# A change to a kernel

A Trainium2 kernel in Tile. Each change is traced through the code before it is run; then its result is given, and at the end why.

## The inputs

From the reference program:

~~~python
D_MODEL = 1024
BATCH = 1
SEQ = 1024
DEPTH = 1
N_MEM = 256
MIX_WIDTH = D_MODEL
ML_HEADS = 4
ML_WIDTH = MIX_WIDTH // 2
ML_HEAD_DIM = ML_WIDTH // ML_HEADS
ML_CHUNK = 64
ML_CONV = 4
SWA_HEAD_DIM = 64
SWA_WIDTH = MIX_WIDTH - ML_WIDTH
SWA_HEADS = SWA_WIDTH // SWA_HEAD_DIM
SWA_KV_HEADS = SWA_HEADS // 4
SWA_GROUP = SWA_HEADS // SWA_KV_HEADS
SWA_KV_WIDTH = SWA_KV_HEADS * SWA_HEAD_DIM
WINDOW = 128
BLOCK = 128
REL_BUCKETS = 32
REL_MAX_DIST = 128
XA_HEADS = 4
XA_HEAD_DIM = D_MODEL // XA_HEADS
D_FF = 256 * ((8 * D_MODEL // 3 + 255) // 256)
FFN_CONV = 3
ALPHA = (2.0 * DEPTH) ** 0.25
BETA = (8.0 * DEPTH) ** -0.25
EPS = 1e-5
IN_SPLITS = (2 * ML_WIDTH, 3 * ML_WIDTH, 4 * ML_WIDTH, 4 * ML_WIDTH + ML_HEADS, 4 * ML_WIDTH + 2 * ML_HEADS, 4 * ML_WIDTH + 2 * ML_HEADS + SWA_WIDTH, 4 * ML_WIDTH + 2 * ML_HEADS + SWA_WIDTH + SWA_KV_WIDTH)
N_IN = IN_SPLITS[-1] + SWA_KV_WIDTH
kernel_name = "hybrid_mlstm_swa_deepnorm_block"
f32 = jnp.float32
def setup_inputs(seed: int = 0) -> dict:
    key = jax.random.key(seed)
    ks = jax.random.split(key, 24)
    nrm = lambda k, shape, s: jax.random.normal(k, shape, f32) * s
    L = DEPTH
    return {
        'x': nrm(ks[0], (BATCH, SEQ, D_MODEL), 1.0),
        'mem': nrm(ks[1], (BATCH, N_MEM, D_MODEL), 1.0),
        'rel_bias': nrm(ks[2], (REL_BUCKETS, SWA_HEADS), 0.5),
        'w_in': nrm(ks[3], (L, D_MODEL, N_IN), D_MODEL ** -0.5),
        'ml_conv_w': nrm(ks[4], (L, ML_CONV, 2 * ML_WIDTH), ML_CONV ** -0.5),
        'ml_conv_b': nrm(ks[5], (L, 2 * ML_WIDTH), 0.02),
        'ml_i_bias': nrm(ks[6], (L, ML_HEADS), 0.1),
        'ml_f_bias': jnp.linspace(3.0, 6.0, ML_HEADS, dtype=f32)[None, :] + nrm(ks[7], (L, ML_HEADS), 0.1),
        'ml_norm_g': 1.0 + nrm(ks[8], (L, ML_WIDTH), 0.05),
        'swa_sinks': nrm(ks[9], (L, SWA_HEADS), 0.5),
        'w_out': nrm(ks[10], (L, MIX_WIDTH, D_MODEL), BETA * MIX_WIDTH ** -0.5),
        'ln1_g': 1.0 + nrm(ks[11], (L, D_MODEL), 0.05),
        'ln1_b': nrm(ks[12], (L, D_MODEL), 0.02),
        'xa_wq': nrm(ks[13], (L, D_MODEL, D_MODEL), D_MODEL ** -0.5),
        'xa_wkv': nrm(ks[14], (L, D_MODEL, 2 * D_MODEL), D_MODEL ** -0.5),
        'xa_wo': nrm(ks[15], (L, D_MODEL, D_MODEL), BETA * D_MODEL ** -0.5),
        'ln2_g': 1.0 + nrm(ks[16], (L, D_MODEL), 0.05),
        'ln2_b': nrm(ks[17], (L, D_MODEL), 0.02),
        'ffn_w_up': nrm(ks[18], (L, D_MODEL, 2 * D_FF), D_MODEL ** -0.5),
        'ffn_conv_w': nrm(ks[19], (L, FFN_CONV, 2 * D_FF), FFN_CONV ** -0.5),
        'ffn_conv_b': nrm(ks[20], (L, 2 * D_FF), 0.02),
        'ffn_w_down': nrm(ks[21], (L, D_FF, D_MODEL), BETA * D_FF ** -0.5),
        'ln3_g': 1.0 + nrm(ks[22], (L, D_MODEL), 0.05),
        'ln3_b': nrm(ks[23], (L, D_MODEL), 0.02),
    }
def setup_inputs(seed=0):
    import zlib
    import numpy as np
    out = dict(_drawn_inputs(seed))
    spreads = {}
    factors = {'ml_conv_b': 8.0,
     'ml_i_bias': 64.0,
     'ml_norm_g': 6.074,
     'swa_sinks': 23.755,
     'ln1_b': 2.748,
     'ln2_b': 2.716,
     'ffn_conv_b': 6.418,
     'ln3_b': 2.912,
     'rel_bias': 3.546}
    for name, (base, spread) in spreads.items():
        noise = np.random.default_rng([zlib.crc32(name.encode()), seed]).standard_normal(out[name].shape)
        drawn = base * np.exp(spread * noise) if base else spread * noise
        out[name] = __import__('jax').numpy.asarray(drawn.astype(out[name].dtype))
    for name, factor in factors.items():
        out[name] = (out[name] * factor).astype(out[name].dtype)
    return out
~~~

## The kernel

This version passes the check below. Parts that the changes do not touch are left out, as marked.

~~~python
from contextlib import ExitStack
import concourse.bass as bass
import concourse.tile as tile
from concourse import mybir
from concourse.masks import make_identity
from concourse._compat import with_exitstack
F32 = mybir.dt.float32
F32R = mybir.dt.float32r
BF16 = mybir.dt.bfloat16
AF = mybir.ActivationFunctionType
ALU = mybir.AluOpType
AX = mybir.AxisListType.X
PSUM = bass.MemoryType.PSUM
P = 128
S = 1024
D = 1024
KT = 8
NM = 256
DFF = 2816
NFT = DFF // P
ALPHA = 2.0 ** 0.25
EPS = 1e-5
NEG = -1.0e30
@with_exitstack
def decoder_layer_kernel(ctx, tc, t, out):
    nc = tc.nc
    MUL, ADD, SUB, MAX, MIN = ALU.mult, ALU.add, ALU.subtract, ALU.max, ALU.min
    const = ctx.enter_context(tc.tile_pool(name="const", bufs=1))
    order = ExitStack()
    if {mybir.EngineType.PE, mybir.EngineType.Activation, mybir.EngineType.DVE, mybir.EngineType.Pool, mybir.EngineType.SP} is None or {mybir.EngineType.PE, mybir.EngineType.Activation, mybir.EngineType.DVE, mybir.EngineType.Pool, mybir.EngineType.SP}:
        order.enter_context(tc.manual_schedule(engines={mybir.EngineType.PE, mybir.EngineType.Activation, mybir.EngineType.DVE, mybir.EngineType.Pool, mybir.EngineType.SP}))
    wp = ctx.enter_context(tc.tile_pool(name="wp", bufs=3))
    act = ctx.enter_context(tc.tile_pool(name="act", bufs=4))
    resp = ctx.enter_context(tc.tile_pool(name="resp", bufs=8))
    sm = ctx.enter_context(tc.tile_pool(name="sm", bufs=4))
    mx = ctx.enter_context(tc.tile_pool(name="mx", bufs=4, space=PSUM))
    stP = ExitStack()
    mo = stP.enter_context(tc.tile_pool(name="mo", bufs=4, space=PSUM))
    clock = [0.0]
    side = []
    def also(gen, first=0.0):
        side.append([gen, clock[0] + first])
        return side[-1]
    def step_of(task):
        try:
            task[1] = clock[0] + next(task[0])
        except StopIteration:
            side.remove(task)
    def tick(us):
        clock[0] += us
        for task in list(side):
            if clock[0] >= task[1]:
                step_of(task)
    def drain(*tasks):
        tasks = tasks or side
        while any(task in side for task in tasks):
            for task in list(tasks):
                if task in side:
                    step_of(task)
    def then(*gens):
        for g in gens:
            yield from g
    def hi_lo(hi, lo, src):
        nc.scalar.copy(hi, src)
        nc.vector.tensor_tensor(lo, in0=src, in1=hi.bitcast(F32), op=SUB)
    cols = lambda *p: [(p + (j,), "w") for j in range(4)]
    wsw = [(("w_cm", i), "w") for i in (4, 0, 1, 2, 3)]
    wqk = [(("w_cm", 5 + i), "w") for i in range(8)]
    plan = cols("w_ta") + wsw + wqk + cols("w_tv") + cols("w_to")
    plan += wsw + cols("w_to") + cols("w_ta") + wqk + cols("w_tv")
    w_out_l = cols("w_out", 0) + cols("w_out", 1)
    plan += w_out_l + cols("wv", 0) + cols("wv", 1) + w_out_l
    plan += [(("wk", i), "m" if i % 2 else "w") for i in range(KT)]
    for h in range(2):
        plan += [(("wq", i), "w") for i in range(KT)] + cols("wo", 0)
        plan += cols("wo", 1)[:3] + [(("wo", 1, 3), "x" if h else "w")]
    for i in range(NFT):
        plan += [(("w_up", 2 * i), "w"), (("w_up", 2 * i + 1), "w"),
                 (("w_down", i), "d" if i < NFT - 2 else "w")]
    pools = {"w": (wp, wp, "whi", "wlo")}
    raws, ready = {}, {}
    used, nraw, nsplit = [0], [0], [0]
    def dram(i):
        ap = t[plan[i][0][0]]
        for j in plan[i][0][1:]:
            ap = ap[j]
        return ap
    def load(n):
        while nraw[0] <= min(n, len(plan) - 1):
            r = nraw[0]
            pool = pools.get(plan[r][1], pools["w"])[0]
            raw = pool.tile([P, 1024], F32, tag="raw", name="raw")
            d = dram(r)
            w = d.shape[1]
            if len(d.shape) == 3:
                w *= d.shape[2]
                nc.sync.dma_start(raw[:, :w].rearrange("p (a b) -> p a b", a=d.shape[1]), d)
            else:
                nc.sync.dma_start(raw[:, :w], d)
            raws[r] = (raw[:, :w], d.shape)
            nraw[0] += 1
    def stage(n):
        while nsplit[0] <= min(n, len(plan) - 1):
            i = nsplit[0]
            load(i + 1)
            raw, shape = raws.pop(i)
            w = raw.shape[1]
            _, pool, th, tl = pools.get(plan[i][1], pools["w"])
            hi = pool.tile([P, 1024], F32R, tag=th, name=th)
            lo = pool.tile([P, 1024], F32R, tag=tl, name=tl)
            hi, lo = hi[:, :w], lo[:, :w]
            nc.scalar.copy(hi, raw)
            eng = nc.gpsimd if plan[i][0][0] in ("w_cm",) and (plan[i][0][0] != "w_cm" or plan[i][0][1] >= 5) else nc.vector
            eng.tensor_tensor(lo, in0=raw, in1=hi.bitcast(F32), op=SUB)
            if len(shape) == 3:
                hi, lo = [v.rearrange("p (a b) -> p a b", a=shape[1]) for v in (hi, lo)]
            ready[i] = (hi, lo)
            nsplit[0] += 1
    def weights(*key, ahead=1):
        i = used[0]
        assert plan[i][0] == key, (plan[i], key)
        used[0] += 1
        stage(i + ahead)
        return ready.pop(i)
    def mm3(ps, ahi, alo, bhi, blo, start, stop):
        nc.tensor.matmul(ps, lhsT=ahi, rhs=bhi, start=start, stop=False)
        nc.tensor.matmul(ps, lhsT=ahi, rhs=blo, start=False, stop=False)
        nc.tensor.matmul(ps, lhsT=alo, rhs=bhi, start=False, stop=stop)
    class Split:
        def __init__(self, pool, tag):
            self.t = [[pool.tile([P, 4, 512], F32R, tag=tag, name=f"a{tag}") for _ in range(2)] for _ in range(2)]
        def hi(self, k, c=slice(None)):
            return self.t[k // 4][0][:, k % 4, c]
        def lo(self, k, c=slice(None)):
            return self.t[k // 4][1][:, k % 4, c]
    class Pair:
        def __init__(self, hi, lo):
            self.h, self.l = hi, lo
        def hi(self, k, c=slice(None)):
            return self.h[:, k, c]
        def lo(self, k, c=slice(None)):
            return self.l[:, k, c]
    def proj_cm(ps, key, x, us=0.65):
        whi, wlo = weights(*key, ahead=2)
        for k in range(KT):
            mm3(ps, whi[:, k, :], wlo[:, k, :], x.hi(k), x.lo(k), k == 0, k == KT - 1)
            tick(us)
    def mm_tiles(n):
        return [mo.tile([P, 512], F32, tag="mo", name="ps") for _ in range(n)]
    def proj_tm(key, x, n, done, nt=4, before=None):
        pss = mm_tiles(nt)
        ws = {}
        us = 0.65 if n > 264 else 0.33
        a, b = range(0, nt // 2), range(nt // 2, nt)
        for j, tts in ((0, a), (1, a), (0, b), (1, b), (2, a), (2, b), (3, a), (3, b)):
            if before:
                before(j, tts is a)
            if j not in ws:
                ws[j] = weights(*key, j, ahead=2 if j != 1 else 0)
            elif (j, tts) == (1, b):
                stage(used[0] + 1)
            for tt in tts:
                for kk in range(2):
                    k, c = 2 * j + kk, slice(tt * P, (tt + 1) * P)
                    mm3(pss[tt][:, :n], x.hi(k, c), x.lo(k, c), ws[j][0][:, kk, :], ws[j][1][:, kk, :],
                        k == 0, k == KT - 1)
                    tick(us)
            if j == 3:
                for tt in tts:
                    done(tt, pss[tt])
    def layer_norm(y, ln, last=0):
        for _ in norm_steps(y, ln, last):
            pass
    def norm_steps(y, ln, last=0):
        st = sm.tile([P, 2, 6], F32, tag="st", name="st")
        for i in range(2):
            nc.vector.bn_stats(st[:, i, :], y[:, i * 512:(i + 1) * 512])
        mv = sm.tile([P, 2], F32, tag="mv", name="mv")
        nc.vector.bn_aggr(mv, st.rearrange("p a b -> p (a b)"))
        rs = sm.tile([P, 2], F32, tag="rs", name="rs")
        nc.gpsimd.tensor_tensor(rs[:, 1:2], in0=mv[:, 1:2], in1=eps_c, op=ADD)
        nc.gpsimd.tensor_tensor(rs[:, 0:1], in0=rs[:, 1:2], in1=mhalf[:, 0:1], op=ALU.pow)
        if last == 2:
            for i in range(2):
                v = slice(i * 512, (i + 1) * 512)
                nc.vector.scalar_tensor_tensor(y[:, v], in0=y[:, v], scalar=mv[:, 0:1], in1=ln[:, 0, v], op0=SUB, op1=MUL)
            for i in range(2):
                v = slice(i * 512, (i + 1) * 512)
                nc.vector.scalar_tensor_tensor(y[:, v], in0=y[:, v], scalar=rs[:, 0:1], in1=ln[:, 1, v], op0=MUL, op1=ADD)
                nc.sync.dma_start(out[7 * P:8 * P, v], y[:, v])
        else:
            nm = sm.tile([P, 1], F32, tag="lnm", name="lnm")
            nc.vector.tensor_scalar(nm, mv[:, 0:1], -1.0, None, MUL)
            nc.scalar.activation(y, y, AF.Identity, bias=nm, scale=1.0)
            yield 1.3
            nc.vector.scalar_tensor_tensor(y, in0=y, scalar=rs[:, 0:1], in1=ln[:, 0, :], op0=MUL, op1=MUL)
            nc.gpsimd.tensor_tensor(y, in0=y, in1=ln[:, 1, :], op=ADD)
    def channel_step(y, dst, tt, jj):
        ps = mx.tile([P, 512], F32, tag="mx", name="tps")
        for k in range(4):
            kk = jj * 4 + k
            nc.tensor.transpose(ps[:, k * P:(k + 1) * P], y[:, kk * P:(kk + 1) * P], ident)
        d = (slice(None), slice(None), slice(tt * P, (tt + 1) * P))
        hi_lo(dst.t[jj][0][d], dst.t[jj][1][d], ps.rearrange("p (k c) -> p k c", k=4))
    def channels(tiles, dst, us):
        for tt in range(4):
            for jj in range(2):
                channel_step(tiles[tt], dst, tt, jj)
                yield us
    def mixed(h, dst, us, first=0):
        for tt in range(first, 4):
            channel_step(h_tiles[4 * h + tt], dst, tt, 0)
            yield us
        for g in range(4):
            hi_lo(dst.hi(4 + g), dst.lo(4 + g), swT[h][g // 2][:, g % 2])
            yield us
    def norms(h, ln, us):
        for tt in range(4):
            yield from norm_steps(y_t[4 * h + tt], ln)
            yield us - 1.3
    def load_ln(i):
        ln = wp.tile([P, 2, D], F32, tag="ln", name="ln", bufs=1)
        nc.sync.dma_start(ln, t[f"ln{i}"])
        return ln
    stA = ExitStack()
    ca = stA.enter_context(tc.tile_pool(name="ca", bufs=1))
    da = stA.enter_context(tc.tile_pool(name="da", bufs=1))
    ta = stA.enter_context(tc.tile_pool(name="ta", bufs=2))
    dr = stA.enter_context(tc.tile_pool(name="dr", bufs=1, space=bass.MemoryType.DRAM))
    kk = [da.tile([P, 5 * P], F32R, name=f"kk{i}") for i in range(2)]
    klo = da.tile([P, 5 * P], F32R, name="klo")
    swv = [da.tile([P, 5, P], F32R, name=f"swv{i}") for i in range(2)]
    halo = da.tile([P, 8, 3], F32, name="halo")
    gat = da.tile([P, 2, 4, 2, 16], F32, name="gat")
    mcol = da.tile([P, 3], F32, name="mcol")
    Cst = da.tile([P, 4, 129], F32, name="Cst")
    h_tiles = [None] * 8
    va_t = [None] * 8
    swT = [None, None]
    y_t = [None] * 8
    def x_raws():
        return [resp.tile([P, 2, 512], F32, tag="res", name="xraw") for j in range(4)]
    def split_x(x, rs, j):
        d = (slice(None), slice(2 * (j % 2), 2 * (j % 2) + 2), slice(None))
        hi_lo(x.t[j // 2][0][d], x.t[j // 2][1][d], rs[j])
    def new_h(h):
        for a in range(2):
            two = resp.tile([P, 2, 512], F32, tag="res", name="ht")
            for b in range(2):
                h_tiles[4 * h + 2 * a + b] = two[:, b, :]
        swT[h] = [resp.tile([P, 2, 512], F32, tag="res", name="swT") for a in range(2)]
    def sw_put(swq, i, ps):
        ks = slice(P, 5 * P)
        for v in range(2):
            a, b = slice(v * 64, v * 64 + 64), slice(64 - v * 64, 128 - v * 64)
            if i < 4:
                nc.scalar.mul(swq[v][a, i, :], ps[a, :], 0.125)
                nc.vector.scalar_tensor_tensor(swq[v][b, i, :], in0=ps[a, :], scalar=0.125,
                                               in1=swq[v][a, i, :].bitcast(F32), op0=MUL, op1=SUB)
            else:
                nc.scalar.copy(kk[v][a, ks], ps[a, :])
                nc.scalar.copy(kk[v][b, ks], ps[a, :])
                nc.vector.tensor_tensor(klo[a, ks], in0=ps[a, :], in1=kk[v][a, ks].bitcast(F32), op=SUB)
    def sw_proj(h, x):
        swq = [da.tile([P, 4, 512], F32R, tag=f"swq{v}", name="swq") for v in range(2)]
        if h == 1:
            for z in (*kk, klo):
                nc.vector.tensor_copy(z[:, 0:P], z[:, 4 * P:5 * P].bitcast(F32))
        for i in (4, 0, 1, 2, 3):
            ps = mm_tiles(1)[0]
            proj_cm(ps, ("w_cm", i), x)
            sw_put(swq, i, ps)
        return swq
    def ta_put(h, tt, ps):
        va = da.tile([P, 4, 129], F32, tag="va", name="va", bufs=5)
        nc.gpsimd.memset(va[:, :, 128:129], 1.0)
        va_t[4 * h + tt] = va
        nc.scalar.copy(va[:, 0, 0:128], ps[:, 0:128])
        hi_lo(swv[0][:, tt + 1, :], swv[1][:, tt + 1, :], ps[:, 128:256])
        for d in range(2):
            nc.vector.tensor_copy(gat[:, :, tt, d, 0:4], ps[:, 256:264].rearrange("p (a b) -> p a b", a=2))
    def tm_a(h, x):
        for z in swv:
            nc.vector.tensor_copy(z[:, 0, :], z[:, 4, :].bitcast(F32))
        proj_tm(("w_ta",), x, 264, lambda tt, ps: ta_put(h, tt, ps))
# ... lines 286 to 288 left out
        pss = mm_tiles(4)
# ... lines 290 to 303 left out
        for tt in range(4):
            ta_put(0, tt, pss[tt])
        return x
    def tm_v(h, x, before=None):
        def done(tt, ps):
            nc.scalar.copy(va_t[4 * h + tt][:, 1:4, 0:128], ps[:, 0:384].rearrange("p (a b) -> p a b", a=3))
        proj_tm(("w_tv",), x, 384, done, before=before)
    def tm_o(h, x, before=None, after=None):
        def done(tt, ps):
            if tt == 2 and after:
                after()
            og = h_tiles[4 * h + tt]
            nc.scalar.activation(og, ps, AF.Tanh, scale=0.5)
            nc.vector.scalar_tensor_tensor(og, in0=og, scalar=1.0, in1=g2, op0=ADD, op1=MUL)
        proj_tm(("w_to",), x, 512, done, before=before)
    def qk_steps(i, ps, dst):
        xc = ta.tile([P, 515], F32, tag="xc", name="xc", bufs=1)
# ... lines 321 to 323 left out
        cv = ta.tile([P, 512], F32, tag="cv", name="cv", bufs=1)
# ... lines 325 to 330 left out
        th = ta.tile([P, 512], F32, tag="th", name="th", bufs=1)
        nc.scalar.activation(th, cv, AF.Tanh, scale=0.5)
        yield 0.65
        nc.vector.scalar_tensor_tensor(dst, in0=th, scalar=1.0, in1=cv, op0=ADD, op1=MUL)
    def qk_proj(h, x):
        qk = [da.tile([P, 4, 512], F32, tag=f"qk{i}", name="qk") for i in range(2)]
        for i in range(8):
            ps = mm_tiles(1)[0]
            proj_cm(ps, ("w_cm", 5 + i), x)
            also(qk_steps(i, ps, qk[i // 4][:, i % 4, :]))
            tick(0)
        return qk
    def swa_logits(h, tt, p, swq):
# ... lines 344 to 346 left out
        lg = mx.tile([P, 2, 256], F32, tag="mx", name="lg")
# ... lines 348 to 352 left out
        L = ta.tile([P, 2, 257], F32, tag="L", name="L", bufs=3)
        nc.gpsimd.tensor_copy(L[:, :, 256], nsnk[:, 2 * p:2 * p + 2])
        nm = sm.tile([P, 2], F32, tag="nm", name="nm")
        sums = sm.tile([P, 2], F32, tag="ssum", name="ssum")
# ... lines 357 to 362 left out
    def swa_exp(h, tt, p, kb, L, nm, sums):
        for b in range(2):
            Lv = L[:, b, kb * P:257]
            nc.scalar.activation(Lv, Lv, AF.Exp, bias=nm[:, b:b + 1], scale=-1.0, accum_out=sums[:, b:b + 1])
    def swa_norm(h, tt, p, kb, L, nm, sums):
        nc.vector.reciprocal(sums, sums)
        for b in range(2):
            Lv = L[:, b, kb * P:256]
            if b < 0:
                nc.scalar.mul(Lv, Lv, sums[:, b:b + 1])
            else:
                nc.vector.tensor_scalar(Lv, Lv, sums[:, b:b + 1], None, MUL)
        return h, tt, p, kb, L
    def swa_turn(h, tt, p, kb, L):
        tp = mx.tile([P, 2, 2, P], F32, tag="mx", name="tp")
        for m in range(kb, 2):
            for b in range(2):
                nc.tensor.transpose(tp[:, m, b, :], L[:, b, m * P:(m + 1) * P], ident)
        pt = [ta.tile([P, 2, 256], F32R, tag=f"pt{v}", name="pt", bufs=1) for v in range(2)]
        tv = tp.rearrange("p m a b -> p m (a b)")
        hi_lo(pt[0][:, kb:, :], pt[1][:, kb:, :], tv[:, kb:, :])
        return h, tt, p, kb, pt
    def swa_values(h, tt, p, kb, pt):
        pv = mx.tile([P, 2, P], F32, tag="mx", name="pv")
        pf = pv.rearrange("p a b -> p (a b)")
        for m in range(kb, 2):
            cc = tt + m
            mm3(pf, swv[0][:, cc, :], swv[1][:, cc, :], pt[0][:, m, :], pt[1][:, m, :], m == kb, m == 1)
        r = slice(64 * (p // 2), 64 * (p // 2) + 64)
        nc.scalar.copy(swT[h][p % 2][r, :, tt * P:(tt + 1) * P], pv[r])
# ... lines 393 to 408 left out
    KC = 0.25 * (P ** -0.5)
    def gates(h, res, us):
        ips = mx.tile([P, 512], F32, tag="mx", name="ips")
        nc.tensor.transpose(ips[:, 0:P], gat[:, 0].rearrange("p a b c -> p (a b c)"), ident)
        nc.tensor.transpose(ips[:, P:2 * P], gat[:, 1].rearrange("p a b c -> p (a b c)"), ident)
        it = ta.tile([P, P], F32, tag="g_i", name="it", bufs=1)
        ft = ta.tile([P, P], F32, tag="g_f", name="ft", bufs=1)
        nc.scalar.activation(it, ips[:, 0:P], AF.Identity, bias=gb[:, 0:1])
        nc.scalar.activation(ft, ips[:, P:2 * P], AF.Identity, bias=gb[:, 1:2])
        e = ta.tile([P, P], F32, tag="g_e", name="e", bufs=1)
        nc.scalar.activation(e, ft, AF.Abs)
        nc.scalar.activation(e, e, AF.Exp, scale=-1.0)
        nc.scalar.activation(e, e, AF.Ln, bias=1.0)
        yield us
        nc.vector.scalar_tensor_tensor(ft, in0=ft, scalar=0.0, in1=e, op0=MIN, op1=SUB)
        bc = ta.tile([P, P], F32, tag="g_b", name="bc", bufs=1)
        nc.vector.tensor_tensor_scan(bc, one_r, ft, 0.0, MUL, ADD)
        R = ta.tile([P, 4, P], F32, tag="g_R", name="R", bufs=1)
        nc.vector.tensor_tensor(R[:, 0, :], in0=it, in1=bc, op=SUB)
        cm = ta.tile([P, P], F32, tag="g_m", name="cm", bufs=1)
# ... lines 429 to 443 left out
        cps = mx.tile([P, 512], F32, tag="mx", name="cps")
        for q in range(4):
            nc.tensor.transpose(cps[:, q * P:(q + 1) * P], R[:, q, :], ident)
        col = ta.tile([P, 4, 4, 4], F32, tag="g_c", name="col", bufs=2)
# ... lines 448 to 450 left out
        for n, src in enumerate((cm, R[:, 1, :])):
            bd = ta.tile([P, 4, P], F32, tag="qw", name="bd", bufs=1)
            nc.vector.tensor_tensor(bd, in0=src.unsqueeze(1).to_broadcast([P, 4, P]),
                                    in1=delta[:, n, :].unsqueeze(2).to_broadcast([P, 4, P]), op=MUL)
            bs = ta.tile([P, 4, P], F32R, tag=f"bs{n}", name="bs", bufs=1)
# ... lines 456 to 461 left out
    def mlstm(h, qk, res, us):
        q, k = qk
        for tt in range(4):
# ... lines 465 to 468 left out
            bps = mx.tile([P, 4, P], F32, tag="mx", name="bps")
            nc.tensor.matmul(bps, lhsT=identb, rhs=maskb, start=True, stop=False)
            nc.tensor.matmul(bps, lhsT=selr[:, tt, :], rhs=bds[0], start=False, stop=True)
            E_ = ta.tile([P, 4, P], F32, tag="E", name="E_", bufs=1)
            for hd in range(4):
                nc.scalar.activation(E_[:, hd, :], bps[:, hd, :], AF.Exp, bias=col[:, 0, tt, hd:hd + 1], scale=1.0)
            sps = mx.tile([P, 4, P], F32, tag="mx", name="sps")
            for hd in range(4):
                nc.tensor.matmul(sps[:, hd, :], lhsT=k[:, hd, cs], rhs=q[:, hd, cs], start=True, stop=True)
            wps = mx.tile([P, 4, P], F32, tag="mx", name="wps")
            nc.tensor.matmul(wps, lhsT=selr[:, tt, :], rhs=bds[1], start=True, stop=True)
            qw = ta.tile([P, 4, P], F32, tag="qw", name="qw", bufs=1)
            nc.vector.tensor_tensor(qw, in0=wps, in1=q[:, :, cs], op=MUL)
            dec = sm.tile([P, 4], F32, tag="dec", name="dec")
            nc.vector.tensor_copy(dec, wps[:, :, 127])
            kps = mx.tile([P, 4, P], F32, tag="mx", name="kps")
            for hd in range(4):
                nc.tensor.transpose(kps[:, hd, :], k[:, hd, cs], ident)
            kw = ta.tile([P, 4, P], F32, tag="kw", name="kw", bufs=1)
# ... lines 488 to 490 left out
            hn = ta.tile([P, 4, P], F32, tag="hn", name="hn", bufs=1)
            nvs = []
            for a in range(2):
                np_ = mx.tile([P, 512], F32, tag="mx", name="np_")
# ... lines 495 to 501 left out
            for a in range(2) if c < 7 else ():
                kvp = mx.tile([P, 512], F32, tag="mx", name="kvp")
# ... lines 504 to 508 left out
            dn = sm.tile([P, 4], F32, tag="dn", name="dn")
            st = sm.tile([P, 4, 6], F32, tag="mst", name="mst")
            mv = sm.tile([P, 4, 2], F32, tag="mmv", name="mmv")
# ... lines 512 to 519 left out
            d2 = sm.tile([P, 4], F32, tag="d2", name="d2")
# ... lines 521 to 534 left out
    def load_res(h):
        for tt in range(4):
            c = 4 * h + tt
            y_t[c] = resp.tile([P, D], F32, tag="res", name="y")
            nc.sync.dma_start(y_t[c], t["x"][c * P:(c + 1) * P, :])
    def add_res(h, tt, ch, ps):
        yv = y_t[4 * h + tt][:, ch * 512:(ch + 1) * 512]
        nc.vector.scalar_tensor_tensor(yv, in0=yv, scalar=ALPHA, in1=ps, op0=MUL, op1=ADD)
    def out_cols(h, wname, x, ch, before=None):
        proj_tm((wname, ch), x, 512, lambda tt, ps: add_res(h, tt, ch, ps), before=before)
    ident = const.tile([P, P], F32, name="ident")
    nc.gpsimd.dma_start(ident, t["ident"])
    eps_c = const.tile([P, 1], F32, name="eps_c")
    nc.gpsimd.memset(eps_c, EPS)
    mhalf = const.tile([P, 4], F32, name="mhalf")
    nc.gpsimd.memset(mhalf, -0.5)
    rb = ta.tile([33, 8], F32, tag="rb", name="rb", bufs=1)
    nc.gpsimd.memset(rb, 1.0)
    nc.gpsimd.dma_start(rb[0:32, :], t["rel_bias"])
    oh = ta.tile([33, 384], F32, tag="xc", name="oh", bufs=1)
    nc.gpsimd.dma_start(oh, t["onehot"])
    gb = ca.tile([P, 2], F32, name="gb")
    nc.gpsimd.dma_start(gb, t["gate_b"])
    mlc = ca.tile([P, 8, 5], F32, name="mlc")
    nc.gpsimd.dma_start(mlc, t["ml_conv"])
    nsnk = ca.tile([P, 8], F32, name="nsnk")
    nc.gpsimd.dma_start(nsnk, t["sinks"])
    delta = ca.tile([P, 3, 4], F32, name="delta")
    nc.gpsimd.dma_start(delta, t["delta"])
    g2 = ca.tile([P, 512], F32, name="g2")
    selr = ca.tile([P, 4, P], F32R, name="selr")
# ... lines 566 to 568 left out
    one_r = ca.tile([P, P], F32, name="one_r")
    nc.gpsimd.memset(one_r, 1.0)
    identb = ca.tile([P, P], BF16, name="identb")
    nc.gpsimd.tensor_copy(identb, ident)
    maskb = ca.tile([P, 4, P], BF16, name="maskb")
# ... lines 574 to 576 left out
    btab = wp.tile([P, 8, 256], F32, tag="ln", name="btab", bufs=1)
    def bias_table():
        ups = mx.tile([P, 512], F32, tag="mx", name="ups")
        nc.tensor.matmul(ups[0:8, 0:384], lhsT=rb, rhs=oh, start=True, stop=True)
        ubs = ta.tile([8, 384], F32, tag="th", name="ubs", bufs=1)
        nc.scalar.copy(ubs, ups[0:8, 0:384])
        ud = dr.tile([8, P, 384], F32, name="ud")
# ... lines 584 to 589 left out
        selw = ta.tile([P, 512], F32, tag="kw", name="selw", bufs=1)
# ... lines 591 to 607 left out
    x1 = []
    def turn_x(j, first):
        if (j, first) == (2, True):
            x1.append(Split(act, "A"))
            for i in range(2):
                split_x(x1[0], rs1, i)
    def turn_rest():
        for i in range(2, 4):
            split_x(x1[0], rs1, i)
    tm_o(0, x, before=turn_x, after=turn_rest)
# ... lines 618 to 622 left out
    tm_o(1, x)
    drain()
    tm_a(1, x)
    also(gates(1, gt1, 5.0))
    s1 = also(swa(1, swq, 3.3), 1.0)
    qk = qk_proj(1, x)
    hT = []
    def turn_h(j, first):
        if (j, first) == (2, True):
            hT.append(Split(act, "A"))
            hT.append(also(mixed(0, hT[0], 1.9)))
    tm_v(1, x, before=turn_h)
    hT, task = hT
    load_res(0)
    also(mlstm(1, qk, gt1, 4.2), 3.0)
    out_cols(0, "w_out", hT, 0, before=lambda j, first: drain(task) if (j, first) == (2, True) else None)
    drain(s1)
    mraw = wp.tile([P, KT, NM], F32, tag="ln", name="mraw", bufs=1)
    nc.sync.dma_start(mraw, t["memT"])
    out_cols(0, "w_out", hT, 1)
    drain()
    stA.close()
    act2 = ctx.enter_context(tc.tile_pool(name="act2", bufs=8))
    fconv = act2.tile([P, 2 * NFT, 4], F32, name="fconv", bufs=1)
    nc.sync.dma_start(fconv, t["fconv"])
    stB = ExitStack()
    wm = stB.enter_context(tc.tile_pool(name="wm", bufs=2))
    pools["m"] = (wm, wm, "whi", "wlo")
    def b_pair(shape, name):
        return Pair(*[act2.tile(shape, F32R, tag="B", name=name) for _ in range(2)])
    mem = b_pair([P, KT, NM], "memT")
    hT = Split(act2, "B")
    for j in range(4):
        c = slice(2 * j, 2 * j + 2)
        hi_lo(mem.h[:, c, :], mem.l[:, c, :], mraw[:, c, :])
        if j < 2:
            channel_step(h_tiles[4 + j], hT, j, 0)
    ln = load_ln(1)
    also(mixed(1, hT, 2.4, 2))
    Vt = b_pair([P, 2, D], "Vt")
    for ch in range(2):
        def put(m, ps):
            ns = slice(ch * 512, (ch + 1) * 512)
            hi_lo(Vt.h[:, m, ns], Vt.l[:, m, ns], ps)
        proj_tm(("wv", ch), mem, 512, put, nt=2)
    drain()
    load_res(1)
    x1T = Split(act, "A")
    also(then(norms(0, ln, 4.5), channels(y_t[0:4], x1T, 2.0)), 1.0)
    for ch in range(2):
        out_cols(1, "w_out", hT, ch)
    drain()
    Kt = b_pair([P, KT, NM], "Kt")
    for i in range(0, KT, 2):
        pss = mm_tiles(2)
        for d in range(2):
            proj_cm(pss[d][:, 0:NM], ("wk", i + d), mem, 0.33)
            hi_lo(Kt.h[:, i + d, :], Kt.l[:, i + d, :], pss[d][:, 0:NM])
    drain()
    stB.close()
    tb = stB.enter_context(tc.tile_pool(name="tb", bufs=1))
    pools["x"] = (wp, tb, "whi", "wlo")
    also(norms(1, ln, 8.0), 2.0)
    def attend(hd, q2, oT, us):
        pT = tb.tile([P, 2, 2, 512], F32R, tag="pT", name="pT")
        prs = []
        for t2 in range(2):
            lg = mx.tile([P, 2, NM], F32, tag="mx", name="xl")
            for a in range(2):
                cs = slice((2 * t2 + a) * P, (2 * t2 + a + 1) * P)
                for d in range(2):
                    mm3(lg[:, a, :], q2[d][:, 0, cs], q2[d][:, 1, cs],
                        Kt.hi(2 * hd + d), Kt.lo(2 * hd + d), d == 0, d == 1)
            nm = sm.tile([P, 2], F32, tag="xnm", name="xnm")
            nc.vector.tensor_reduce(nm, lg, axis=AX, op=MAX, negate=True)
            nc.vector.tensor_scalar(nm, nm, 0.0625, None, MUL)
            pr = tb.tile([P, 2, NM], F32, tag="pr", name="pr", bufs=2)
            su = sm.tile([P, 2], F32, tag="xsu", name="xsu")
            for a in range(2):
                nc.scalar.activation(pr[:, a, :], lg[:, a, :], AF.Exp, bias=nm[:, a:a + 1], scale=0.0625,
                                     accum_out=su[:, a:a + 1])
            prs.append(pr)
            yield 0.65
            nc.vector.reciprocal(su, su)
# ... lines 707 to 709 left out
        for t2 in range(2):
            tp = mx.tile([P, 2, 2, P], F32, tag="mx", name="xtp")
            for m in range(2):
                for a in range(2):
                    nc.tensor.transpose(tp[:, m, a, :], prs[t2][:, a, m * P:(m + 1) * P], ident)
            cs = slice(t2 * 256, t2 * 256 + 256)
            hi_lo(pT[:, 0, :, cs], pT[:, 1, :, cs], tp.rearrange("p m a b -> p m (a b)"))
            yield us
        for d in range(2):
            kt = 2 * hd + d
            vs = slice(kt * P, (kt + 1) * P)
            ps = mx.tile([P, 512], F32, tag="mx", name="xo")
            for m in range(2):
                mm3(ps, Vt.hi(m, vs), Vt.lo(m, vs), pT[:, 0, m, :], pT[:, 1, m, :], m == 0, m == 1)
            hi_lo(oT.hi(kt), oT.lo(kt), ps)
            yield us
    def queries(xT):
        oT = Split(act2, "B")
        for hd in range(4):
            q2 = []
            for d in range(2):
                ps = mm_tiles(1)[0]
                proj_cm(ps, ("wq", 2 * hd + d), xT)
                q = tb.tile([P, 2, 512], F32R, tag="q2", name="q2", bufs=3)
                hi_lo(q[:, 0, :], q[:, 1, :], ps)
                q2.append(q)
            also(attend(hd, q2, oT, 1.5), 0.7)
        return oT
    def settle(j, first):
        if (j, first) == (3, True):
            drain()
    oT = queries(x1T)
    out_cols(0, "wo", oT, 0, before=settle)
    ln = load_ln(2)
    x1T = Split(act, "A")
    also(channels(y_t[4:8], x1T, 2.0))
    out_cols(0, "wo", oT, 1)
    drain()
    also(norms(0, ln, 8.0), 1.0)
    oT = queries(x1T)
    out_cols(1, "wo", oT, 0, before=settle)
    x2T = [Split(act, "A"), None]
    also(channels(y_t[0:4], x2T[0], 1.5))
    def last_cols():
        pss = mm_tiles(4)
        ws = []
        for tt in range(4):
            for j in range(4):
                if tt == 0:
                    ws.append(weights("wo", 1, j, ahead=2 if j < 2 else 0))
                if tt == 3 and j in (1, 2):
                    stage(used[0] + j - 1)
                for kk in range(2):
                    k, c = 2 * j + kk, slice(tt * P, (tt + 1) * P)
                    mm3(pss[tt], oT.hi(k, c), oT.lo(k, c), ws[j][0][:, kk, :], ws[j][1][:, kk, :], k == 0, k == KT - 1)
                    tick(0.65)
            add_res(1, tt, 1, pss[tt])
            if tt == 0:
                x2T[1] = Split(act2, "B")
            also(iter_channels(tt))
            tick(0)
    def iter_channels(tt):
        yield from norm_steps(y_t[4 + tt], ln)
        yield 6.5
        for jj in range(2):
            channel_step(y_t[4 + tt], x2T[1], tt, jj)
            yield 0.6
    last_cols()
    order.close()
    stP.close()
    mm = ctx.enter_context(tc.tile_pool(name="mm", bufs=2, space=PSUM))
    stB.close()
    tf = ctx.enter_context(tc.tile_pool(name="tf", bufs=2))
    dwp = ctx.enter_context(tc.tile_pool(name="dwp", bufs=2))
    pools["d"] = (wp, dwp, "dhi", "dlo")
    ln = load_ln(3)
    def up_half(w, ps2, h):
        for k in range(KT):
            mm3(ps2[:, h, :], w[0][:, k, :], w[1][:, k, :], x2T[h].hi(k), x2T[h].lo(k), k == 0, k == KT - 1)
            tick(0.65)
    def up_conv(i, ps2):
        ps = ps2.rearrange("p a b -> p (a b)")
        u = tf.tile([P, S], F32, tag="u%d" % (i % 2), name="u")
        nc.scalar.activation(u, ps, AF.Identity, bias=fconv[:, i, 3:4], scale=fconv[:, i, 2:3])
        nc.vector.scalar_tensor_tensor(u[:, 1:S], in0=ps[:, 0:S - 1], scalar=fconv[:, i, 1:2],
                                       in1=u[:, 1:S], op0=MUL, op1=ADD)
        nc.vector.scalar_tensor_tensor(u[:, 2:S], in0=ps[:, 0:S - 2], scalar=fconv[:, i, 0:1],
                                       in1=u[:, 2:S], op0=MUL, op1=ADD)
        return u
    NG = NFT // 2
    done = []
    def up_pair(i):
        us, started = [], []
        if i == 0:
            for v in range(2):
                w = weights("w_up", v)
                ps2 = mm.tile([P, 2, 512], F32, tag="mm", name="ups_")
                up_half(w, ps2, 0)
                started.append((w, ps2))
            drain()
        for v in range(2):
            if i:
                w = weights("w_up", 2 * i + v)
                ps2 = mm.tile([P, 2, 512], F32, tag="mm", name="ups_")
                up_half(w, ps2, 0)
            else:
                w, ps2 = started[v]
            up_half(w, ps2, 1)
            us.append(up_conv(2 * i + v, ps2))
            if v == 0:
                nc.scalar.activation(us[0], us[0], AF.Gelu_apprx_tanh)
        ug, uv = us
        nc.gpsimd.tensor_tensor(ug, in0=ug, in1=uv, op=MUL)
        a = act2.tile([P, 2, S], F32R, tag="B", name="ag")
        hi_lo(a[:, 0, :], a[:, 1, :], ug)
        dhi, dlo = weights("w_down", i)
        return a[:, 0, :], a[:, 1, :], dhi, dlo
    def down_group(pairs, first, last):
        n = len(pairs)
        for c in range(8):
            cs = slice(c * P, (c + 1) * P)
            for ch in range(2):
                ns = slice(ch * 512, (ch + 1) * 512)
                ps = mx.tile([P, 512], F32, tag="mx", name="dps")
                for i, (ah, al, dhi, dlo) in enumerate(pairs):
                    mm3(ps, ah[:, cs], al[:, cs], dhi[:, ns], dlo[:, ns], i == 0, i == n - 1)
                yv = y_t[c][:, ns]
                if first:
                    nc.vector.scalar_tensor_tensor(yv, in0=yv, scalar=ALPHA, in1=ps, op0=MUL, op1=ADD)
                else:
                    nc.vector.tensor_tensor(yv, in0=ps, in1=yv, op=ADD)
            if last:
                layer_norm(y_t[c], ln, 2 if c == 7 else 0)
                if c < 7:
                    nc.sync.dma_start(out[cs, :], y_t[c])
    prev = None
    for g in range(NG):
        cur = [up_pair(2 * g), up_pair(2 * g + 1)]
        if prev is not None and g < NG - 1:
            down_group(prev, g == 1, False)
            prev = cur
        elif prev is None:
            prev = cur
    down_group(prev + cur, False, True)
_OUT = ((1024, 1024), "float32")
def _layout(inp):
    import numpy as np
    a = {k: np.asarray(v) for k, v in inp.items()}
    def cm(w):
        n = w.shape[1] // 128
        return w.reshape(8, 128, n, 128).transpose(2, 1, 0, 3)
    def tm(w):
        return w.reshape(4, 2, 128, w.shape[1]).transpose(0, 2, 1, 3)
    def tm2(w):
        return np.stack([tm(w[:, :512]), tm(w[:, 512:])])
    def rows(v):
        return np.broadcast_to(v, (128, v.shape[-1]))
    r = {}
    x = a["x"][0]
# ... lines 869 to 921 left out
def kernel(**inputs):
# ... lines 923 to 928 left out
    for name, a in arrays.items():
        feed[f"in_{name}"] = a
        t[name] = nc.dram_tensor(f"in_{name}", a.shape, mybir.dt.from_np(a.dtype), kind="ExternalInput").ap()
    out = nc.dram_tensor("out_0", _OUT[0], F32, kind="ExternalOutput").ap()
# ... lines 933 to 937 left out
~~~

## The check

Each version is built for the chip and then run in the instruction-level simulator with its race detector on. The run must end, and the outputs must be finite and agree with the reference within bounds. A version can fail by a data race, a semaphore race, a deadlock, NaN or inf, wrong values, a read of memory that it has not written, or a refusal by the build. The simulator fills memory that was never written with NaN and refuses most reads of bytes that still belong to an earlier tile. Tile gives a tile its slot at its first write; tiles of one tag take their slots in the order in which the code first writes them, while other ready work may be reordered; a deadlock over slots is found when the kernel is built. The race detector takes semaphore waits and drains, with what follows from them, as order. Queue order serves between TensorE's matmuls and transposes, except in the row-tile case below; on another engine it does not order a compute instruction's write after an earlier compute instruction's read, whatever the distance. It also counts as data races, when nothing orders them, two engines on one PSUM bank and 32-partition quadrant, reads included; two matmuls from different row tiles of one tiling mode into one bank and quadrant; and two Pool instructions in which different Q7 cores both read or both write the same 16 partitions, the cores being counted from each operand's start partition. A wait on an engine's compute instruction covers its earlier compute instructions. Most reads of SBUF or PSUM bytes last written under another tensor's name are refused, padding included.

## Change 1, to the kernel above

~~~diff
--- before.py
+++ after.py
@@ -26,9 +26,7 @@
     nc = tc.nc
     MUL, ADD, SUB, MAX, MIN = ALU.mult, ALU.add, ALU.subtract, ALU.max, ALU.min
     const = ctx.enter_context(tc.tile_pool(name="const", bufs=1))
-    order = ExitStack()
-    if {mybir.EngineType.PE, mybir.EngineType.Activation, mybir.EngineType.DVE, mybir.EngineType.Pool, mybir.EngineType.SP} is None or {mybir.EngineType.PE, mybir.EngineType.Activation, mybir.EngineType.DVE, mybir.EngineType.Pool, mybir.EngineType.SP}:
-        order.enter_context(tc.manual_schedule(engines={mybir.EngineType.PE, mybir.EngineType.Activation, mybir.EngineType.DVE, mybir.EngineType.Pool, mybir.EngineType.SP}))
+    ctx.enter_context(tc.manual_schedule())
     wp = ctx.enter_context(tc.tile_pool(name="wp", bufs=3))
     act = ctx.enter_context(tc.tile_pool(name="act", bufs=4))
     resp = ctx.enter_context(tc.tile_pool(name="resp", bufs=8))
@@ -75,8 +73,10 @@
         plan += [(("wq", i), "w") for i in range(KT)] + cols("wo", 0)
         plan += cols("wo", 1)[:3] + [(("wo", 1, 3), "x" if h else "w")]
     for i in range(NFT):
-        plan += [(("w_up", 2 * i), "w"), (("w_up", 2 * i + 1), "w"),
-                 (("w_down", i), "d" if i < NFT - 2 else "w")]
+        plan += [(("w_up", 2 * i), "w"), (("w_up", 2 * i + 1), "w")]
+        if i > 1:
+            plan += [(("w_down", i - 2), "d")]
+    plan += [(("w_down", i), "w") for i in (NFT - 2, NFT - 1)]
     pools = {"w": (wp, wp, "whi", "wlo")}
     raws, ready = {}, {}
     used, nraw, nsplit = [0], [0], [0]
@@ -171,10 +171,12 @@
     def layer_norm(y, ln, last=0):
         for _ in norm_steps(y, ln, last):
             pass
-    def norm_steps(y, ln, last=0):
-        st = sm.tile([P, 2, 6], F32, tag="st", name="st")
-        for i in range(2):
-            nc.vector.bn_stats(st[:, i, :], y[:, i * 512:(i + 1) * 512])
+    def norm_steps(y, ln, last=0, nb=0.65):
+        st = sm.tile([P, 3, 6], F32, tag="st", name="st")
+        cuts = (0, 512, 768, 1024) if last == 2 and 0 else (0, 512, 1024)
+        for i, (a, b) in enumerate(zip(cuts, cuts[1:])):
+            nc.vector.bn_stats(st[:, i, :], y[:, a:b])
+        st = st[:, :len(cuts) - 1, :]
         mv = sm.tile([P, 2], F32, tag="mv", name="mv")
         nc.vector.bn_aggr(mv, st.rearrange("p a b -> p (a b)"))
         rs = sm.tile([P, 2], F32, tag="rs", name="rs")
@@ -191,6 +193,7 @@
         else:
             nm = sm.tile([P, 1], F32, tag="lnm", name="lnm")
             nc.vector.tensor_scalar(nm, mv[:, 0:1], -1.0, None, MUL)
+            yield nb
             nc.scalar.activation(y, y, AF.Identity, bias=nm, scale=1.0)
             yield 1.3
             nc.vector.scalar_tensor_tensor(y, in0=y, scalar=rs[:, 0:1], in1=ln[:, 0, :], op0=MUL, op1=MUL)
@@ -217,7 +220,7 @@
     def norms(h, ln, us):
         for tt in range(4):
             yield from norm_steps(y_t[4 * h + tt], ln)
-            yield us - 1.3
+            yield us - 1.3 - 0.65
     def load_ln(i):
         ln = wp.tile([P, 2, D], F32, tag="ln", name="ln", bufs=1)
         nc.sync.dma_start(ln, t[f"ln{i}"])
@@ -657,7 +660,6 @@
         hi_lo(mem.h[:, c, :], mem.l[:, c, :], mraw[:, c, :])
         if j < 2:
             channel_step(h_tiles[4 + j], hT, j, 0)
-    ln = load_ln(1)
     also(mixed(1, hT, 2.4, 2))
     Vt = b_pair([P, 2, D], "Vt")
     for ch in range(2):
@@ -665,10 +667,12 @@
             ns = slice(ch * 512, (ch + 1) * 512)
             hi_lo(Vt.h[:, m, ns], Vt.l[:, m, ns], ps)
         proj_tm(("wv", ch), mem, 512, put, nt=2)
+        if ch == 0:
+            ln = load_ln(1)
     drain()
     load_res(1)
     x1T = Split(act, "A")
-    also(then(norms(0, ln, 4.5), channels(y_t[0:4], x1T, 2.0)), 1.0)
+    also(then(norms(0, ln, 5.5), channels(y_t[0:4], x1T, 1.8)), 1.0)
     for ch in range(2):
         out_cols(1, "w_out", hT, ch)
     drain()
@@ -742,7 +746,7 @@
     out_cols(0, "wo", oT, 0, before=settle)
     ln = load_ln(2)
     x1T = Split(act, "A")
-    also(channels(y_t[4:8], x1T, 2.0))
+    also(channels(y_t[4:8], x1T, 1.8))
     out_cols(0, "wo", oT, 1)
     drain()
     also(norms(0, ln, 8.0), 1.0)
@@ -766,16 +770,15 @@
             add_res(1, tt, 1, pss[tt])
             if tt == 0:
                 x2T[1] = Split(act2, "B")
-            also(iter_channels(tt))
+            also(iter_channels(tt, 1.95))
             tick(0)
-    def iter_channels(tt):
-        yield from norm_steps(y_t[4 + tt], ln)
+    def iter_channels(tt, us):
+        yield from norm_steps(y_t[4 + tt], ln, 0, us)
         yield 6.5
         for jj in range(2):
             channel_step(y_t[4 + tt], x2T[1], tt, jj)
             yield 0.6
     last_cols()
-    order.close()
     stP.close()
     mm = ctx.enter_context(tc.tile_pool(name="mm", bufs=2, space=PSUM))
     stB.close()
@@ -787,70 +790,112 @@
         for k in range(KT):
             mm3(ps2[:, h, :], w[0][:, k, :], w[1][:, k, :], x2T[h].hi(k), x2T[h].lo(k), k == 0, k == KT - 1)
             tick(0.65)
-    def up_conv(i, ps2):
+    def up_conv_half(i, ps2, u, h):
+        o = 512 * h
         ps = ps2.rearrange("p a b -> p (a b)")
-        u = tf.tile([P, S], F32, tag="u%d" % (i % 2), name="u")
+        nc.scalar.activation(u[:, o:o + 512], ps[:, o:o + 512], AF.Identity, bias=fconv[:, i, 3:4],
+                             scale=fconv[:, i, 2:3])
+        for d in (1, 2):
+            a = max(o, d)
+            nc.vector.scalar_tensor_tensor(u[:, a:o + 512], in0=ps[:, a - d:o + 512 - d], scalar=fconv[:, i, 2 - d:3 - d],
+                                           in1=u[:, a:o + 512], op0=MUL, op1=ADD)
+    def last_value(i, w, ps2, ug, a):
+        uv = tf.tile([P, S], F32, tag="u1", name="u")
+        for h in range(2):
+            up_half(w, ps2, h)
+            up_conv_half(i, ps2, uv, h)
+            c = slice(512 * h, 512 * h + 512)
+            nc.vector.tensor_tensor(ug[:, c], in0=ug[:, c], in1=uv[:, c], op=MUL)
+            hi_lo(a[:, 0, c], a[:, 1, c], ug[:, c])
+    def conv_steps(i, ps2, u):
+        ps = ps2.rearrange("p a b -> p (a b)")
         nc.scalar.activation(u, ps, AF.Identity, bias=fconv[:, i, 3:4], scale=fconv[:, i, 2:3])
-        nc.vector.scalar_tensor_tensor(u[:, 1:S], in0=ps[:, 0:S - 1], scalar=fconv[:, i, 1:2],
-                                       in1=u[:, 1:S], op0=MUL, op1=ADD)
-        nc.vector.scalar_tensor_tensor(u[:, 2:S], in0=ps[:, 0:S - 2], scalar=fconv[:, i, 0:1],
-                                       in1=u[:, 2:S], op0=MUL, op1=ADD)
-        return u
-    NG = NFT // 2
-    done = []
+        yield 1.3
+        for d in (1, 2):
+            nc.vector.scalar_tensor_tensor(u[:, d:S], in0=ps[:, 0:S - d], scalar=fconv[:, i, 2 - d:3 - d],
+                                           in1=u[:, d:S], op0=MUL, op1=ADD)
+        yield 3.9
+    def gate_steps(i, ps2, u):
+        yield from conv_steps(i, ps2, u)
+        nc.scalar.activation(u, u, AF.Gelu_apprx_tanh)
+    def value_steps(i, ps2, u, ug, a):
+        yield from conv_steps(i, ps2, u)
+        nc.gpsimd.tensor_tensor(ug, in0=ug, in1=u, op=MUL)
+        yield 2.6
+        nc.scalar.copy(a[:, 0, :], ug)
+        yield 1.3
+        nc.vector.tensor_tensor(a[:, 1, :], in0=ug, in1=a[:, 0, :].bitcast(F32), op=SUB)
     def up_pair(i):
-        us, started = [], []
+        w = [None, None]
+        pss = [None, None]
+        us = [None, None]
+        a = act2.tile([P, 2, S], F32R, tag="B", name="ag")
+        def half(v, h):
+            if h == 0:
+                w[v] = weights("w_up", 2 * i + v, ahead=2)
+                pss[v] = mm.tile([P, 2, 512], F32, tag="mm", name="ups_")
+            up_half(w[v], pss[v], h)
+        def rest(v):
+            us[v] = tf.tile([P, S], F32, tag=f"u{v}", name="u")
+            also(value_steps(2 * i + 1, pss[1], us[1], us[0], a) if v else gate_steps(2 * i, pss[0], us[0]))
+            tick(0)
         if i == 0:
+            half(0, 0)
+            half(1, 0)
+            drain()
             for v in range(2):
-                w = weights("w_up", v)
-                ps2 = mm.tile([P, 2, 512], F32, tag="mm", name="ups_")
-                up_half(w, ps2, 0)
-                started.append((w, ps2))
-            drain()
-        for v in range(2):
-            if i:
-                w = weights("w_up", 2 * i + v)
-                ps2 = mm.tile([P, 2, 512], F32, tag="mm", name="ups_")
-                up_half(w, ps2, 0)
-            else:
-                w, ps2 = started[v]
-            up_half(w, ps2, 1)
-            us.append(up_conv(2 * i + v, ps2))
-            if v == 0:
-                nc.scalar.activation(us[0], us[0], AF.Gelu_apprx_tanh)
-        ug, uv = us
-        nc.gpsimd.tensor_tensor(ug, in0=ug, in1=uv, op=MUL)
-        a = act2.tile([P, 2, S], F32R, tag="B", name="ag")
-        hi_lo(a[:, 0, :], a[:, 1, :], ug)
-        dhi, dlo = weights("w_down", i)
-        return a[:, 0, :], a[:, 1, :], dhi, dlo
+                half(v, 1)
+                rest(v)
+            return a
+        half(0, 0)
+        half(0, 1)
+        rest(0)
+        if i < NFT - 1:
+            half(1, 0)
+            half(1, 1)
+            rest(1)
+        else:
+            w = weights("w_up", 2 * i + 1, ahead=2)
+            ps2 = mm.tile([P, 2, 512], F32, tag="mm", name="ups_")
+            last_value(2 * i + 1, w, ps2, us[0], a)
+        return a
     def down_group(pairs, first, last):
         n = len(pairs)
         for c in range(8):
             cs = slice(c * P, (c + 1) * P)
             for ch in range(2):
-                ns = slice(ch * 512, (ch + 1) * 512)
                 ps = mx.tile([P, 512], F32, tag="mx", name="dps")
-                for i, (ah, al, dhi, dlo) in enumerate(pairs):
-                    mm3(ps, ah[:, cs], al[:, cs], dhi[:, ns], dlo[:, ns], i == 0, i == n - 1)
-                yv = y_t[c][:, ns]
-                if first:
-                    nc.vector.scalar_tensor_tensor(yv, in0=yv, scalar=ALPHA, in1=ps, op0=MUL, op1=ADD)
+                for b in range(2) if last and c == 7 and ch == 1 else (None,):
+                    v = slice(ch * 512, (ch + 1) * 512) if b is None else slice(512 + 256 * b, 768 + 256 * b)
+                    w = slice(0, 512) if b is None else slice(256 * b, 256 * b + 256)
+                    for i, (a, (dhi, dlo)) in enumerate(pairs):
+                        mm3(ps[:, w], a[:, 0, cs], a[:, 1, cs], dhi[:, v], dlo[:, v], i == 0, i == n - 1)
+                        tick(0.65 if b is None else 0.33)
+                    yv = y_t[c][:, v]
+                    if first:
+                        nc.vector.scalar_tensor_tensor(yv, in0=yv, scalar=ALPHA, in1=ps[:, w], op0=MUL, op1=ADD)
+                    else:
+                        nc.vector.tensor_tensor(yv, in0=ps[:, w], in1=yv, op=ADD)
+            if last:
+                if c == 7:
+                    drain()
+                    layer_norm(y_t[c], ln, 2)
                 else:
-                    nc.vector.tensor_tensor(yv, in0=ps, in1=yv, op=ADD)
-            if last:
-                layer_norm(y_t[c], ln, 2 if c == 7 else 0)
-                if c < 7:
-                    nc.sync.dma_start(out[cs, :], y_t[c])
-    prev = None
-    for g in range(NG):
-        cur = [up_pair(2 * g), up_pair(2 * g + 1)]
-        if prev is not None and g < NG - 1:
-            down_group(prev, g == 1, False)
-            prev = cur
-        elif prev is None:
-            prev = cur
-    down_group(prev + cur, False, True)
+                    also(last_norm(c))
+                    tick(0)
+    def last_norm(c):
+        yield from norm_steps(y_t[c], ln, 0, 1.3)
+        nc.sync.dma_start(out[c * P:(c + 1) * P, :], y_t[c])
+    acts, downs = [], []
+    for i in range(NFT):
+        acts.append(up_pair(i))
+        if i > 1:
+            downs.append(weights("w_down", i - 2, ahead=2 if i < NFT - 1 else 1))
+        if i % 2 and 1 < i < NFT - 1:
+            down_group([(acts[j], downs[j]) for j in (i - 3, i - 2)], i == 3, False)
+    downs += [weights("w_down", NFT - 2, ahead=1), weights("w_down", NFT - 1, ahead=0)]
+    drain()
+    down_group([(acts[j], downs[j]) for j in range(NFT - 4, NFT)], False, True)
 _OUT = ((1024, 1024), "float32")
 def _layout(inp):
     import numpy as np
~~~

### Trace

1. Hunks in order.
   - `manual_schedule()` takes no engine list and lasts for the whole kernel, because `order.close()` is gone.
   - `plan` puts `w_down(i-2)` after `w_up(2i+1)` from i = 2 on, tagged "d"; w_down 20 and 21 come last, tagged "w".
   - `norm_steps`: `st` becomes [P,3,6] and is sliced back to 2; there is a new `yield nb`. `norms` subtracts 0.65.
   - `load_ln(1)` moves after the first `wv` half; several waits in us change.
   - `iter_channels` gets `us`.
   - FFN: new `up_conv_half`, `last_value`, `conv_steps`, `gate_steps`, `value_steps`; `up_pair` calls `weights(..., ahead=2)`; `down_group` takes pairs and splits the last column block; there is a new `last_norm` and a new main loop. Tags touched: whi, wlo, raw (wp, 3 slots each), dhi, dlo (dwp, 2), "B" (8), mm (2), mx (4), u0/u1 (2).

2. `plan` against use. Use order is up0, up1, up2, up3, up4, up5, down0, up6, up7, down1, and so on. The loop calls `up_pair(i)` and then `weights("w_down", i - 2)` for i > 1, and the plan has the same order. At i = 21: up42, up43, down19, then down20, down21. The assert `plan[i][0] == key` holds throughout.

3. `st`: `cuts = ... if last == 2 and 0 else (0, 512, 1024)` always takes three cuts, so two `bn_stats` fill rows 0 and 1. `st[:, :2, :]` then goes to `bn_aggr`; row 2 is never read. Closed by the slice line.

4. `load_ln(1)`: tag "ln" has one slot, held before by `mraw`. `mraw` is read by the four `hi_lo` calls earlier in the code, and the DMA comes after them. `norms(0, ln, ...)` is registered after the load. No stale name.

5. dhi/dlo, 2 slots. down0 is staged by `weights(up4, ahead=2)`, down1 by `weights(up6, ahead=2)`, and both are read in `down_group` at i = 3. `weights(down1, ahead=2)` at i = 3 stages up8 and up9 only. down2 is staged at i = 4 by up8's call, after `down_group(0,1)`. Middle: at i = 11 `down_group` reads 8 and 9, and down10 is staged at i = 12. Last: down18 at i = 20, down19 at i = 21, after the group (16,17) of i = 19. The two slots suffice.

6. "B", 8 slots: `x2T[1]` holds four, leaving four for `ag`. At i = 3 acts 0 to 3 are live; act 4's first write is in `value_steps` of i = 4, after `down_group(0,1)`. The final group reads 18 to 21, four tiles. Fits.

7. mm, 2 slots. At i = 0 both are taken. At i = 1 `half(0,0)` rewrites slot 0; the readers in `conv_steps` were issued at 0 and 1.3 us after `rest(0)`, and `half(1,1)` ticks 5.2 us in between. So the readers come first in the code.

8. whi/wlo, 3 slots, the steady trip. At i = 4: `weights(up8, ahead=2)` has up8, up9 and down2 staged. `weights(up9)` then stages up10, a third "w" tile, with up8's reads already issued. `weights(down2, ahead=2)` stages up11, which takes up8's slot after its last read. Fits.

9. whi/wlo, the first trip, which has a different order: `half(0, 0)`, `half(1, 0)`, `drain()`, then for each v `half(v, 1)`. Entry state: in `last_cols` at tt = 3, `stage(used[0] + j - 1)` stages up0 (j = 1, the slot of wo 1,0) and up1 (j = 2, the slot of wo 1,1). (wo 1,3) lies in `tb`, tag "x", for the second half; (wo 1,2) holds the third slot until its last matmul.
   - `half(0,0)`: `weights(up0, ahead=2)` stages up2 into the third slot. Live: up0, up1, up2, all three slots.
   - `half(1,0)`: `weights(up1, ahead=2)` calls `stage(index of up3)`. `plan` puts up3 directly after up2 (w_down starts only with i = 2), tagged "w". So a fourth whi tile and a fourth wlo tile are made, and their first writes `nc.scalar.copy(hi, raw)` and the subtraction on `nc.vector` are issued here.
   - The slot due is up0's. Is up0 finished? No: `half(0, 1)` still calls `up_half(w[0], pss[0], 1)`, later in the code. The earlier version called `weights("w_up", v)` with ahead=1, which stopped at up2.

10. Does that later reader depend on the blocked copy? `up_half(w[0], ..., 1)` reads `x2T[1]`, written by `channel_step` in `iter_channels`, through `hi_lo`: `nc.scalar.copy` and `nc.vector.tensor_tensor`. When are the last of these issued? `iter_channels(3, 1.95)` starts at clock T with `tick(0)`. Its steps fall at about T+1.95 (the Identity activation), T+3.25 (scale and bias), and about T+9.75 and T+10.4 (the two channel steps). `half(0,0)` ticks 8 x 0.65 = 5.2 us, so up3's staging stands at T+5.2, ahead of tile 3's channel steps. Those come in `half(1,0)`'s ticks or in `drain()`.
    So the ACT order is: copy into up3's hi, then the copies that fill `x2T[1]` for tt = 3. PE's order: `half(1,0)`, the transposes, then `half(0,1)`.
    The cycle: ACT's up3 copy waits for the release of up0's slot; the release waits for `half(0,1)`'s matmuls; those wait for tile 3's copies in `x2T[1]`; those sit behind the up3 copy on ACT. The Trainium skill's PSUM page gives ScalarE and VectorE strict FIFO queues, so the later copy cannot pass. DVE has the same knot through wlo.

11. Could the scheduler move the up3 copy back? `manual_schedule()` now covers this section too. The earlier code listed the engines explicitly, and the new call without a list replaces it; read as all engines, ACT keeps code order. Were ACT and DVE free to be reordered, the copy and the subtraction could be deferred and the cycle would vanish. That reading is the only way out. The older `proj_tm` shows the same limit being respected: `ahead=2 if j != 1 else 0`, with `stage(used[0] + 1)` only at `(1, b)`, after tile j = 0's last use.

12. The rest, briefly. `down_group` for c = 7, ch = 1 uses two column halves of one `dps` tile one after the other; the first half's group is complete before the second's `start`, so the cleared bits do no harm, and Tile orders the DVE read against PE within the tile. `last_norm` issues its store after the steps that write `y_t[c]`. `value_steps` uses `nc.gpsimd` on SBUF operands only. `last_value` computes half 0 before half 1, and half 1's shifted reads `a - d` touch bank 0 data that is already written. No fault found there.

13. Weighing: the one fault is the fourth whi/wlo tile at the first pair, with a slot release that depends on work queued behind its first write. It does not depend on timing, and a slot cycle is found when the kernel is built. The forecast is a deadlock; the remaining doubt is whether an argument-less `manual_schedule()` fixes ACT's and DVE's order.

Verdict before the run: it deadlocks (chance of passing: 8 in 100).

### Result

The version deadlocked.

~~~text
DeadlockException: Deadlock detected!
Tile whi_7020 (needed by I-7022, InstTensorCopy from kernel.py::112) is waiting for a slot of tag 'whi' (without tag= or offset=, a tile's tag is its name) of pool 'wp' (bufs=3); all of that tag's slots are held by whi_6914, whi_6927, whi_6972.
Tile raw_7195 (needed by I-7196, InstDMACopy from kernel.py::99) is waiting for a slot of tag 'raw' (without tag= or offset=, a tile's tag is its name) of pool 'wp' (bufs=3); all of that tag's slots are held by raw_6970, raw_7018, raw_7132.
If the tiles on a line above must be live at the same time, raise bufs= for their tag or give some of them another tag.
  line 978, in kernel: with tile.TileContext(nc) as tc:
~~~

## Trying a fix

Step 9 found this fault, and step 10 its cycle: whi_7020 is likely up3, and the holders whi_6914, whi_6927 and whi_6972 up0, up1 and up2. raw_7195 is only queued behind it. The repair must stage up3 after `half(0, 1)` and `half(1, 1)`.

~~~diff
--- before.py
+++ after.py
@@ -833,5 +833,5 @@
         def half(v, h):
             if h == 0:
-                w[v] = weights("w_up", 2 * i + v, ahead=2)
+                w[v] = weights("w_up", 2 * i + v, ahead=2 if i or not v else 1)
                 pss[v] = mm.tile([P, 2, 512], F32, tag="mm", name="ups_")
             up_half(w[v], pss[v], h)
~~~

At i = 0 the second call now stops at up2, so three whi and three wlo tiles are live. At i = 1, up3 and up4 are staged after the last reads of up0 and up1 in code order; from there the steady trip of step 8 holds. Raw has three slots, which is enough at that point. The remaining risk is a race or an order fault in the new generators that the deadlock hid, such as the GELU step before `last_value`. Chance of passing: 88 in 100.

The patched version passed the check.

The run confirms that up1's call with ahead=1 at i = 0 removes the deadlock, and none of the new generators failed the check; the patched version was not run on a chip. The patch cures the fault and gives up splitting up3 during the first pair. The try's "must stage up3 after `half(0, 1)` and `half(1, 1)`" is too strict: up0's last reads, in `half(0, 1)`, need only what is issued up to `drain()`, so by the rule below up3 could be staged from there on; that placing was not run.

## Why change 1 failed

The deciding rule is from the code and the setting: `whi` and `wlo` have three slots each in `wp`, and tiles take them by first writes in code order. On an engine that keeps code order, a first write must not stand ahead of work that the last reader of its slot needs. Before the change `plan` put w_down 0, tagged "d", right after up1, and `weights("w_up", v)` had ahead=1, so the two calls before `drain()` staged nothing beyond w_down 0, which lies in `dwp`.

On a chip. The build stops while the instructions are being ordered, so no program exists and nothing reaches a chip.

The trace in hindsight. The forecast was right, and steps 9 and 10 decided it. One remark in step 9 is false: the earlier version did not stop at up2, because with its `plan` ahead=1 on up1 stopped at w_down 0; the forecast does not rest on it. In step 5, `weights(down1, ahead=2)` stages up9 alone, since up7's call with ahead=2 has already staged up8; the count of dhi and dlo is unaffected. Step 11's reading of an argument-less `manual_schedule()` as fixing ACT order was an assumption; the result agrees with it, since a freely ordered copy could have been deferred. Step 12's lines are unchanged in the patched version, which passed.

To carry over. When prefetch depth or load order changes over a pool of n slots under a fixed schedule, count the live tiles at each trip whose order differs, the first above all, and check whether the last reader of the slot due waits on work queued behind the new tile's first write.
